# Transformer block with gated linear attention, convolution and mixture of experts

A Trainium2 kernel in Tile, and a series of changes to it. Each change is traced through the code, then its result is given.

The kernel runs one block over 256 tokens of width 1024. Projection weights stream by DMA through a ring of `NB` = 12 blocks, are split into high and low float32r parts, and are multiplied in three passes into PSUM, while the table `todo` places the attention, convolution and router steps between the weight blocks. The attention scales queries and keys by exponentials of gate sums that restart every 64 tokens, so that scores come from plain matmuls in blocks of 128 tokens. The expert part loops over 16 groups of four experts: eight first-layer units fill a `pa` tile, `act` gates it, four second-layer units fill the next one, and `combine` adds the result to `total`. Tiles of one pool tag share slots, and every access is ordered after the earlier accesses of the same data on which it depends.

## The inputs

The reference program's inputs, by name, type and shape:

~~~text
x: float32 [1, 256, 1024]
c: float32 [1, 1024]
mod_w: float32 [1, 1024, 6144]
mod_b: float32 [1, 6144]
norm1_g: float32 [1, 1024]
w_in: float32 [1, 1024, 8208]
gate_w2: float32 [1, 16, 512]
gate_b: float32 [1, 512]
gla_norm_g: float32 [1, 1024]
conv_w: float32 [1, 3, 1024]
w_gla_out: float32 [1, 1024, 1024]
w_conv_out: float32 [1, 1024, 1024]
w_out: float32 [1, 1024, 1024]
norm2_g: float32 [1, 1024]
router_group_w: float32 [1, 1024, 8]
router_group_b: float32 [1, 8]
router_expert_w: float32 [1, 1024, 64]
router_expert_b: float32 [1, 64]
expert_w1: float32 [1, 64, 1024, 512]
expert_w3: float32 [1, 64, 1024, 512]
expert_w2: float32 [1, 64, 512, 1024]
final_norm_g: float32 [1024]
~~~

## The kernel

This version passes the check below. Parts that the changes do not touch are left out, as marked.

~~~python
from contextlib import ExitStack
import concourse.bass as bass
import concourse.tile as tile
from concourse import mybir
from concourse._compat import with_exitstack
F32 = mybir.dt.float32
F32R = mybir.dt.float32r
BF = mybir.dt.bfloat16
I32 = mybir.dt.int32
U32 = mybir.dt.uint32
AF = mybir.ActivationFunctionType
OP = mybir.AluOpType
AX = mybir.AxisListType
D = 1024
KT = 8
TOK = 256
TT = 2
H = 4
NE = 64
CAP = 32
EPG = 4
NGRP = NE // EPG
NU = 12
NOV = 15
LASTC = ((0, 512), (512, 256), (768, 128), (896, 128))
LASTN = (2, 2, 4, 4)
NB = 12
WARM = 4
FAR = 8192.0
START = (2, 2, 0, 2, 8)
XS = 38
MODS = (16, 17, 18, 19, 22, 26, 27, 28, 31, 33, 34, 35, 37, 39, 41, 43, 45, 47, 49, 51, 52, 53, 54, 55, 56, 57, 58,
        59, 60, 61, 62, 63)
LA = 5
SPLIT = ("T6", "T7", "T3")
EPS = 1e-6
CB, CN1, CN2, CGG, CCW, CGB, NCOL = 0, 48, 56, 64, 72, 96, 100
class Halves:
    def __init__(self, *parts):
        self.parts = parts
    def rearrange(self, *a, b):
        self.view = [p.rearrange("p (b k) -> p b k", b=b // 2) for p in self.parts]
        return self
    def __getitem__(self, i):
        return self.view[i[1] // 2][:, i[1] % 2, i[2]]
class Stream:
    def __init__(self, nc, pool, ring, blocks, units):
        self.nc, self.pool, self.ring, self.blocks, self.units = nc, pool, ring, blocks, units
        self.nb, self.at, self.last = 0, {}, {}
        self.tiles, self.tags, self.n = {}, {}, 0
    def bfree(self, i):
        if self.nb < len(self.blocks):
            key, src = self.blocks[self.nb]
            self.nb += 1
            self.at[key] = i
            self.nc.sync.dma_start(self.ring[:, i], src)
            return
        if i // 4 not in self.last:
            self.last[i // 4] = self.units[self.n]
            self.n += 1
            key = self.last[i // 4][0]
            self.tiles[key], self.tags[key] = self.slot(i // 4), i // 4
        j = i % 4
        self.nc.sync.dma_start(self.ring[:, i], self.last[i // 4][1][0][1][:, 1024 * j:1024 * j + 1024])
    def block(self, *key):
        return self.ring[:, self.at[key]]
    def bdone(self, *key):
        self.bfree(self.at.pop(key))
    def slot(self, tag):
        if isinstance(tag, Halves):
            return tag
        if isinstance(tag, int):
            return self.ring[:, 4 * tag:4 * tag + 4].rearrange("p a b -> p (a b)")
        return self.pool.tile([128, 4096], F32, name="unit", tag=tag)
    def free(self, tag):
# ... lines 76 to 85 left out
        for dst, src in pieces:
            self.nc.sync.dma_start(dst(t), src)
    def done(self, key, keep=False):
        tag = self.tags.pop(key)
        del self.tiles[key]
        if not keep and not isinstance(tag, Halves):
            self.free(tag)
        return tag
@with_exitstack
def trunk_kernel(ctx: ExitStack, tc: tile.TileContext, xT: bass.AP, c: bass.AP, modw: bass.AP,
# ... lines 96 to 99 left out
    V, S, T, G = nc.vector, nc.scalar, nc.tensor, nc.gpsimd
    sm = ctx.enter_context(tc.tile_pool(name="sm", bufs=1))
    big = ctx.enter_context(tc.tile_pool(name="big", bufs=1))
    pm = ctx.enter_context(tc.tile_pool(name="pm", bufs=1, space=bass.MemoryType.PSUM))
    pz_cm = tc.tile_pool(name="pz", bufs=1, space=bass.MemoryType.PSUM)
# ... lines 105 to 108 left out
    def mt(*shape):
        i = mring[rot["m"] % len(mring)]
        rot["m"] += 1
        return pm.tile([128, *(shape or (512,))], F32, name="m", tag=f"M{i}")
    def zt(*shape):
        i = rot["z"] % 4
        rot["z"] += 1
        return pz.tile([128, *(shape or (2, TOK))], F32, name="z", tag=f"Z{i}")
    def bcast_rows(ap, n):
        return bass.AP(tensor=ap.tensor, offset=ap.offset, ap=[[0, 128], [1, n]])
    def fl(t):
        return t.rearrange("p a b -> p (a b)")
# ... lines 121 to 152 left out
    ring = big.tile([128, NB, 1024], F32, name="ring", tag="R")
    st = Stream(nc, big, ring, blocks, units)
    def unit(*u):
        return st.tiles[u].rearrange("p (b k) -> p b k", b=4)
    xt = big.tile([128, 4, 1024], F32, name="xt", tag="T5")
    cB, scr = xt[:, 2], xt[:, 3]
    xres = xt[:, 0:2].rearrange("p a (k t) -> p (a k) t", t=TOK)
    e11 = big.tile([128, 4096], F32, name="e11", tag="T11")
# ... lines 161 to 164 left out
    colt = sm.tile([128, NCOL], F32, name="colt")
# ... lines 166 to 171 left out
    gt2 = sm.tile([128, 1024], F32, name="gt")
    wrt = gt2[:, 0:576].rearrange("p (k e) -> p k e", k=KT)
    rbt = gt2[:, 576:648]
    for i in range(NB):
        st.bfree(i)
    G.iota(jp, pattern=[[1, 128]], base=0, channel_multiplier=-1)
    onesb = sm.tile([128, 128], BF, name="onesb")
    V.memset(onesb, 1.0)
    cold = zt(512)
    def start_warm(i):
        for _ in range(START[i]):
            T.matmul(cold, onesb, onesb[:, None, :].to_broadcast([128, 4, 128]), start=True, stop=True)
    start_warm(0)
    onesf = sm.tile([128, 128], F32, name="onesf")
    V.memset(onesf, 1.0)
    epsc = sm.tile([128, 1], F32, name="epsc")
    V.memset(epsc, EPS)
    onec = onesf[:, 0:1]
    ident = sm.tile([128, 128], F32, name="ident")
    V.tensor_scalar(ident, jp, 0.0, None, op0=OP.is_equal)
    cmask = sm.tile([128, 128], I32, name="cmask")
    V.tensor_scalar(cmask, jp, 0.0, None, op0=OP.is_ge)
    tri = sm.tile([128, 128], BF, name="tri")
    V.tensor_scalar(tri, jp, 0.0, None, op0=OP.is_gt)
    trif = sm.tile([128, 128], BF, name="trif")
    V.scalar_tensor_tensor(trif, ident, -FAR, tri, op0=OP.mult, op1=OP.add)
    io = sm.tile([128, 128], F32, name="io")
    G.iota(io, pattern=[[1, 128]], base=0, channel_multiplier=0, allow_small_or_imprecise_dtypes=True)
    iof = sm.tile([128, CAP], F32, name="iof")
    V.tensor_scalar(iof, io[:, :CAP], FAR, None, op0=OP.subtract)
    iog = sm.tile([128, NGRP + 4], F32, name="iog")
    G.iota(iog, pattern=[[128, NGRP + 4]], base=0, channel_multiplier=0,
           allow_small_or_imprecise_dtypes=True)
    G.memset(smask, 1.0)
    G.memset(smask.rearrange("p (c t) -> p c t", t=64)[:, :, 0:1], 0.0)
    P1 = sm.tile([128, 2, TT, 128], F32, name="P1")
    G.memset(P1, 0.0)
    for h in range(H):
        G.memset(P1[32 * h:32 * h + 1, h // 2, h % 2], 1.0)
    scr2 = sm.tile([128, 256], F32, name="scr2")
    modc = sm.tile([128, 48], F32, name="modc")
    dum = sm.tile([128, 1], F32, name="dum")
    def mod_blk(i, b):
        V.scalar_tensor_tensor(scr, st.block("m", i, b), 1.0, cB, op0=OP.mult, op1=OP.mult,
                               accum_out=modc[:, 4 * i + b:4 * i + b + 1])
        st.bdone("m", i, b)
    def mod_add(i):
        s = slice(4 * i, 4 * i + 4)
        V.tensor_add(modc[:, s], modc[:, s], colt[:, CB + 4 * i:CB + 4 * i + 4])
    t8 = big.tile([128, 2, 2048], F32, name="t8", tag="T8")
    xnt, hf = (t8[:, i].rearrange("p (k t) -> p k t", k=KT) for i in range(2))
    A1 = sm.tile([128, KT], F32, name="A1")
    hhl = big.tile([128, 2, KT, TOK], F32R, name="hhl", tag="T4")
    hl = (hhl[:, 0], hhl[:, 1])
    b1 = sm.tile([128, KT], F32, name="b1")
    ngb = sm.tile([128, H], F32, name="ngb")
    def xnorm(k):
        V.tensor_mul(xnt[:, k], xres[:, k], rstd1 if k else pr1[:, :TOK])
    def mods(k):
        for i in range(2):
            mod_blk(2 * (k // 4) + i, k % 4)
    def h_mod(k):
        i, b = k // 4, k % 4
        S.activation(A1[:, k:k + 1], modc[:, 8 * i + b:8 * i + b + 1], AF.Identity,
                     scale=colt[:, CN1 + k:CN1 + k + 1], bias=b1[:, k:k + 1])
        sh = modc[:, 8 * i + 4 + b:8 * i + 5 + b]
        S.activation(sh, sh, AF.Identity, bias=colt[:, CB + 8 * i + 4 + b:CB + 8 * i + 5 + b])
        S.activation(hf[:, k], xnt[:, k], AF.Identity, scale=A1[:, k:k + 1], bias=sh)
        S.copy(hl[0][:, k], hf[:, k])
    def h_lo(k):
        V.tensor_sub(hl[1][:, k], hf[:, k], hl[0][:, k].bitcast(F32))
# ... lines 243 to 263 left out
    rc = sm.tile([128, TT], F32, name="rc")
# ... lines 265 to 273 left out
    spt = [big.tile([128, 2, 2, 1024], F32R, name="sp", tag=t) for t in SPLIT]
    def sp_slot(b):
        p = b // 2
        return p % 3 if p <= XS else (p - XS - 1) % 2
    def sp(b):
        return spt[sp_slot(b)][:, b % 2]
    def split_h(b):
        if b >= len(items):
            return
        kind, n, i = items[b]
        S.copy(sp(b)[:, 0], st.block("w", n, i))
    def split_l(b):
        if b >= len(items):
            return
        kind, n, i = items[b]
        t = sp(b)
        V.tensor_sub(t[:, 1], st.block("w", n, i), t[:, 0].bitcast(F32))
        st.bdone("w", n, i)
    PASSES = ((0, 0), (0, 1), (1, 0))
    def mm_blk(b, ps, rhs, k0=0, k1=KT, clear=True):
        t = sp(b).rearrange("p s (k m) -> p s k m", k=KT)
        for k in range(k0, k1):
            for n, (ws, rs) in enumerate(PASSES):
                T.matmul(ps, t[:, ws, k], rhs[rs][:, k], start=(clear and k == 0 and n == 0),
                         stop=(k == KT - 1 and n == 2), skip_group_check=True)
    def mm_qk(b, kk):
        t = sp(b).rearrange("p s (h m) -> p s h m", h=2 * H)
        for n, (ws, rs) in enumerate(PASSES):
            for h in range(2 * H):
                pb = (pq, pk)[h // H][h % H // 2]
                T.matmul(pb[:, h % 2], t[:, ws, h], hl[rs][:, kk],
                         start=(kk == 0 and h % 2 == 0 and n == 0),
                         stop=(kk == KT - 1 and h % 2 == 1 and n == 2), skip_group_check=True)
    def mm_v(b, kk, pv):
        t = sp(b)
        for n, (ws, rs) in enumerate(PASSES):
            for tt in range(TT):
                for hh in range(2):
                    T.matmul(pv[tt][hh], hl[rs][:, kk, 128 * tt:128 * tt + 128],
                             t[:, ws, 512 * hh:512 * hh + 512],
                             start=(kk == 0 and n == 0), stop=(kk == 7 and n == 2))
    def prep(b):
        k = b // 2
        split_h(b)
        if b % 2 == 0:
# ... lines 319 to 327 left out
            if k == 0:
                S.copy(rstd1, pr1[:, :TOK])
                xnorm(1)
    def small_loads():
        S.dma_start(wgt, wgd)
        S.dma_start(gw2t, gw2)
    def late_loads():
        S.dma_start(wrt, wr)
        S.dma_start(rbt, bcast_rows(rb, 72))
    L = {}
    t9 = big.tile([128, 4, 1024], F32, name="t9", tag="T9")
    gb = big.tile([128, 4, H, TOK], F32, name="gb", tag="T10")
    la, bb, eq, ek = (t9[:, i].rearrange("p (h t) -> p h t", h=H) for i in range(4))
    L["sr"], L["osq"] = (t9[:, 2 * i:2 * i + 2].rearrange("p a (k t) -> p (a k) t", t=TOK) for i in range(2))
    L["v"] = t8[:, 0].rearrange("p (t d) -> p t d", t=2)
    L["o"] = gb[:, 2:4].rearrange("p a h t -> p (a h) t")
    wE, qx, kx = gb[:, 0, 0:2].rearrange("p h t -> p (h t)"), gb[:, 1], gb[:, 3]
    wE = wE.rearrange("p (a t) -> p a t", t=64)
    kd, qd = (gb[:, 2].rearrange("p h t -> p (h t)")[:, 512 * i:512 * i + 512].rearrange("p (h t) -> p h t", h=H)
              for i in range(2))
    decay = sm.tile([128, 2, H], F32, name="decay")
    def half(t, c):
        return t.rearrange("p h (a c t) -> p (h a) c t", c=2, t=64)[:, :, c]
    def gate0():
        ps = zt(512)
        for k in range(KT):
            j = k % 4
            T.matmul(ps[32 * j:32 * j + 32, :TOK], wgt[:, k], hf[:, k], start=(k < 4), stop=(k >= 4))
        L["pg"] = ps
    def gate0b():
        S.copy(gdt, L["pg"][:, :TOK])
    def gate1(i):
        ps = zt()
        for j in range(2):
            h = 2 * i + j
            T.matmul(ps[:, j], gw2t[:, 128 * h:128 * h + 128], gdt, start=True, stop=True)
        L["pg", i] = ps
        rot["z"] += i
    def gate_abs():
        for h in range(H):
            S.activation(bb[:, h], L["pg", h // 2][:, h % 2], AF.Abs, bias=colt[:, CGB + h:CGB + h + 1])
    def gate_min():
        for h in range(H):
            S.activation(la[:, h], L["pg", h // 2][:, h % 2], AF.Relu, bias=ngb[:, h:h + 1], scale=-1.0)
    def gate2():
        S.activation(bb, bb, AF.Exp, scale=-1.0)
    def gate3():
        S.activation(bb, bb, AF.Ln, bias=onec)
    def gate4():
        V.tensor_add(la, la, bb)
        V.tensor_tensor_scan(fl(bb), smask, fl(la), 0.0, op0=OP.mult, op1=OP.add)
    def gate5():
        V.tensor_sub(wE, half(bb, 0)[:, :, 63:64].to_broadcast([128, 8, 64]), half(bb, 0))
    def gate6():
        for d, sg in ((ek, -1.0), (eq, 1.0)):
            S.activation(half(d, 0), wE, AF.Exp, scale=sg / 16)
            S.activation(half(d, 1), half(bb, 1), AF.Exp, scale=-sg / 16)
        for c in range(2):
            S.activation(decay[:, c], bb[:, :, 64 * c + 127], AF.Exp, scale=-1.0 / 16)
    def gla_setup():
        g2 = big.tile([128, 4, 1024], F32, name="gc", tag="T11")
        L["at0"] = g2[:, 0].rearrange("p (h i) -> p h i", h=H)
        L["at1"] = g2[:, 1, 0:512].rearrange("p (h i) -> p h i", h=H)
        G.memset(L["at0"][:, :, 0:128], 0.0)
        G.memset(L["at1"], 0.0)
    def gla_far():
        for d, x, c, o in ((kd, kx, 0, 0), (qd, qx, 1, 128)):
            V.tensor_mul(d, x[:, :, o:o + 128], decay[:, c, :, None].to_broadcast([128, H, 128]))
    def gla_attn():
        L["pa"] = []
        a, b = slice(0, 128), slice(128, 256)
        for k, q in ((kx[:, :, a], qx[:, :, a]), (kx[:, :, b], qx[:, :, b]), (kd, qd)):
            ps = mt(H, 128)
            for h in range(H):
                if k is kd:
                    T.matmul(ps[:, h], k[:, h], q[:, h], start=True, stop=True)
                    continue
                T.matmul(ps[0:64, h, 0:64], k[:, h, 0:64], q[:, h, 0:64], start=True, stop=True, skip_group_check=True)
                T.matmul(ps[:, h, 64:128], k[:, h], q[:, h, 64:128], start=True, stop=True, skip_group_check=True)
            L["pa"].append(ps)
    def gla_near(tt):
        t, ps = (L["at0"][:, :, 0:128], L["at1"])[tt], L["pa"][tt]
        for n, c in ((64, 0), (128, 64)):
            V.copy_predicated(t[:n, :, c:c + 64], cmask[:n, None, c:c + 64].to_broadcast([n, H, 64]), ps[:n, :, c:c + 64])
    def gla_cross():
        S.copy(L["at0"][:, :, 128:256], L["pa"][2])
    def gla_o(h):
        ps = mt(2, TOK)
        vt = L["v"]
        for a in range(2):
            f = 256 * h + 128 * a
            T.matmul(ps[:, a], vt[:, 0, f:f + 128], L["at0"][:, h], start=(a == 0), stop=False, skip_group_check=True)
            T.matmul(ps[:, a, 128:256], vt[:, 1, f:f + 128], L["at1"][:, h], start=False, stop=(a == 1),
                     skip_group_check=True)
        L["po", h] = ps
    def gla_o2(h):
        S.copy(L["o"][:, 2 * h:2 * h + 2], L["po", h])
        S.activation(L["osq"][:, 2 * h:2 * h + 2], L["po", h], AF.Square)
    def gla_ss():
        ps = mt()
        for a in range(2):
            for h in range(H):
                T.matmul(ps[32 * h:32 * h + 32, :TOK], onesf[:, :32], L["osq"][:, 2 * h + a],
                         start=(a == 0), stop=(a == 1))
        L["pr"] = ps
    def gla_ss2():
        S.activation(scr2, L["pr"][:, :TOK], AF.Sqrt, bias=epsc, scale=1.0 / 256)
    def gla_ss3():
        V.reciprocal(scr2, scr2)
    def gla_ss4():
        L["rso"] = []
        for h in range(H):
            if h % 2 == 0:
                L["rso"].append(mt(2, TOK))
            T.matmul(L["rso"][h // 2][:, h % 2], P1[:, h // 2, h % 2], scr2, start=True, stop=True)
    def o_norm(h):
        oT = L["o"]
        o = oT[:, 2 * h:2 * h + 2]
        V.tensor_mul(o, o, L["rso"][h // 2][:, h % 2:h % 2 + 1].to_broadcast([128, 2, TOK]))
        for k in (2 * h, 2 * h + 1):
            V.scalar_tensor_tensor(oT[:, k], oT[:, k], colt[:, CGG + k:CGG + k + 1], L["sr"][:, k],
                                   op0=OP.mult, op1=OP.mult)
    def put_h(dst, x, s):
        S.copy(dst[:, 0, s], x)
    def put_l(dst, x, s):
        V.tensor_sub(dst[:, 1, s], x, dst[:, 0, s].bitcast(F32))
    def o_split(h, f):
        if f is put_h and h == 0:
            L["ohl"] = big.tile([128, 2, KT, TOK], F32R, name="ohl", tag="T11")
        f(L["ohl"], L["o"][:, 2 * h:2 * h + 2], slice(2 * h, 2 * h + 2))
    def conv_tap0(s):
        for k in range(s.start, s.stop):
            S.activation(cu1[:, k], cu0[:, k], AF.Identity, scale=colt[:, CCW + 16 + k:CCW + 17 + k])
    def conv_taps(s):
        for k in range(s.start, s.stop):
            u, t = cu0[:, k], cu1[:, k]
            for j in (1, 0):
                d = 2 - j
                V.scalar_tensor_tensor(t[:, d:], u[:, :TOK - d], colt[:, CCW + 8 * j + k:CCW + 8 * j + k + 1],
                                       t[:, d:], op0=OP.mult, op1=OP.add)
    todo = {}
    def at(i, f, *a):
        todo.setdefault(i, []).append((f, a))
    def first(i, f, *a):
        todo.setdefault((i, "first"), []).append((f, a))
    def pre(i, f, *a):
        todo.setdefault((i, "pre"), []).append((f, a))
    at(8, small_loads)
    at(14, late_loads)
    first(15, lambda: v_evac())
    at(16, gate0)
    first(17, gate0b)
    at(17, gate1, 0)
    at(17, gate1, 1)
    first(18, gate_abs)
    pre(18, gate_min)
    first(19, gate2)
    first(20, gate3)
    at(20, gate4)
    at(21, gate5)
    first(22, gate6)
    at(23, lambda: k_evac(0))
    at(24, lambda: k_evac(1))
    at(25, lambda: q_evac())
    at(25, gla_setup)
    at(26, gla_far)
    at(40, st.free, "T12")
    at(27, gla_attn)
    first(28, gla_cross)
    pre(29, gla_near, 0)
    pre(29, gla_near, 1)
    at(33, gla_o, 0)
    at(33, gla_o, 1)
    first(34, gla_o2, 0)
    first(34, gla_o2, 1)
    at(34, gla_o, 2)
    at(34, gla_o, 3)
    first(35, gla_o2, 2)
    first(35, gla_o2, 3)
    at(36, gla_ss)
    first(37, gla_ss2)
    pre(38, gla_ss3)
    at(39, gla_ss4)
    for h in range(H):
# ... lines 512 to 517 left out
            if i == 3:
                at(b, mod_add, m)
    A2 = sm.tile([128, KT], F32, name="A2")
    B2 = modc[:, 24:32]
    rconst = sm.tile([128, 72], F32, name="rconst")
    ssq = sm.tile([128, TT, 5], F32, name="ssq")
    r8 = xt[:, 1]
    def pre_router():
        V.scalar_tensor_tensor(A2, modc[:, 32:40], 1.0, colt[:, CN2:CN2 + 8], op0=OP.add, op1=OP.mult)
        ps = mt()
        for k in range(KT):
            T.matmul(ps[:, :72], B2[:, k:k + 1].to_broadcast([128, 128]), wrt[:, k],
                     start=(k == 0), stop=(k == KT - 1))
        V.tensor_add(rconst, ps[:, :72], rbt)
        V.tensor_mul(wrt, wrt, A2[:, :, None].to_broadcast([128, KT, 72]))
        S.activation(dum, epsc, AF.Sqrt)
    at(74, pre_router)
    def x1_out(k, ps):
        V.scalar_tensor_tensor(xres[:, k], ps, modc[:, 16 + k:17 + k], xres[:, k], op0=OP.mult, op1=OP.add)
    def x1_logits(k, pt):
        for tt in range(TT):
            T.transpose(pt(tt), xres[:, k, 128 * tt:128 * tt + 128], ident)
        for tt in range(TT):
            s = slice(128 * tt, 128 * tt + 128)
            T.matmul(L["pl"][:, tt, :72], xres[:, k, s], wrt[:, k], start=(k == 0 and tt == 0),
                     stop=(k == 7), skip_group_check=True)
    def x1_stats(q):
        pt = mt(TT, 2, 128)
        for j in range(2):
            x1_logits(2 * q + j, lambda tt: pt[:, tt, j])
        for tt in range(TT):
            S.activation(scr2, fl(pt[:, tt]), AF.Square, accum_out=ssq[:, tt, q:q + 1])
        acc4 = L["acc"].rearrange("p t (q d) -> p t q d", q=4)
        S.copy(acc4[:, :, q], pt.rearrange("p t j d -> p t (j d)"))
    def x1_stat(k):
        pt = [mt(128) for _ in range(TT)]
        x1_logits(k, lambda tt: pt[tt])
        c = slice(128 * k, 128 * k + 128)
        V.tensor_copy(L["acc"][:, 1, c], pt[1])
        S.activation(scr2[:, 0:128], pt[0], AF.Square, accum_out=ssq[:, 0, k - 3:k - 2])
        V.scalar_tensor_tensor(scr2[:, 128:256], L["acc"][:, 1, c], 1.0, L["acc"][:, 1, c], op0=OP.mult, op1=OP.mult,
                               accum_out=ssq[:, 1, k - 3:k - 2])
        S.copy(L["acc"][:, 0, c], pt[0])
    pv = [[zt(512) for _ in range(2)] for _ in range(TT)]
    pk, pq = ([pm.tile([128, 2, TOK], F32, name="m", tag=f"M{2 * j + i}") for i in range(2)] for j in range(2))
# ... lines 563 to 565 left out
    def c_evac(s, ps):
        S.copy(cu0[:, s], ps)
    def q_evac():
        for j in range(2):
            V.scalar_tensor_tensor(qx[:, 2 * j:2 * j + 2], pq[j], 128.0 ** -0.5, eq[:, 2 * j:2 * j + 2],
                                   op0=OP.mult, op1=OP.mult)
    def k_evac(j):
        s = slice(2 * j, 2 * j + 2)
        V.tensor_mul(kx[:, s], pk[j], ek[:, s])
    def b_evac(q, ps):
        if q == 0:
            L["chl"] = big.tile([128, 2, KT, TOK], F32R, name="chl", tag="T9")
        x = cu1[:, 2 * q:2 * q + 2]
        V.tensor_mul(x, x, ps)
    def b_high(q):
        s = slice(2 * q, 2 * q + 2)
        put_h(L["chl"], cu1[:, s], s)
    def b_low(q):
        s = slice(2 * q, 2 * q + 2)
        put_l(L["chl"], cu1[:, s], s)
        if q == 3:
            st.free("T10")
    def v_evac():
        for hh in range(2):
            for tt in range(TT):
                (V.tensor_copy if tt else S.copy)(L["v"][:, tt, 512 * hh:512 * hh + 512], pv[tt][hh])
    def r_evac(q, ps):
        S.activation(L["sr"][:, 2 * q:2 * q + 2], ps, AF.Silu)
    def evac(b, kind, n, i, ps):
# ... lines 595 to 617 left out
        elif kind in "ag":
            if kind == "a" and q == 0:
                L["sg"] = big.tile([128, 2, KT, TOK], F32, name="sg", tag="T8")
# ... lines 621 to 625 left out
        elif kind == "C":
            if q == 0:
                L["yhl"] = big.tile([128, 2, KT, TOK], F32R, name="yhl", tag="T4")
# ... lines 629 to 642 left out
    def o_setup():
        wk = big.tile([128, 2, TT, D], F32, name="wk", tag="T8")
        L["acc"], L["sum"] = wk[:, 0], wk[:, 1]
        st.free(Halves(xt[:, 2:4].rearrange("p a b -> p (a b)"), wk[:, 1].rearrange("p a b -> p (a b)")))
        L["pl"] = mt(2, 128)
        mring.remove((rot["m"] - 1) % 4)
        rot["m"] = 0
    def run(b):
        for f, a in todo.pop(b, []):
            f(*a)
# ... lines 653 to 704 left out
    rs = sm.tile([128, 4], F32, name="rs")
    std = sm.tile([128, TT], F32, name="std")
# ... lines 707 to 710 left out
    def scratch(*shape):
        n = 1
        for d in shape:
            n *= d
        t = r8[:, o[0]:o[0] + n]
        o[0] += n
        assert o[0] <= 1024
        if len(shape) == 2:
            t = t.rearrange("p (a b) -> p a b", a=shape[0])
        return t
# ... lines 721 to 724 left out
    OO = sm.tile([128, 2, 2, 64], BF, name="OO")
# ... lines 726 to 733 left out
    def keep_warm(n):
        for _ in range(n):
            T.matmul(warm, ident, xres[:, 0:2].rearrange("p k t -> p (k t)"), start=True, stop=True)
    warm = zt(512)
    rank = sm.tile([128, 2, 2], F32, name="rank")
    dst = sm.tile([128, 2, 2], F32, name="dst")
    dov = sm.tile([128, 2, 2], F32, name="dov")
    wt = sm.tile([128, 2, 2], F32, name="wt")
    dg = sm.tile([128, 4, NGRP], F32, name="dg")
    dgo = sm.tile([128, 4, 4], F32, name="dgo")
    ebi = sm.tile([128, 3, 16], I32, name="ebi")
# ... lines 745 to 772 left out
    def places():
        V.tensor_scalar(dst, ei[:, :, 0:2], float(CAP), None, op0=OP.mult)
        for tt in range(TT):
            for k in range(2):
                V.scalar_tensor_tensor(prr[:, tt, k], pc[:, tt], FAR, OO[:, tt, k], op0=OP.add, op1=OP.mult,
                                       accum_out=rank[:, tt, k:k + 1])
        V.tensor_add(dst, dst, rank)
        V.tensor_scalar(big8, rank, float(CAP), 8192.0, op0=OP.is_ge, op1=OP.mult)
        V.tensor_add(dst, dst, big8)
        S.copy(cnt, pc[:, 2])
    pz_cm.__exit__(None, None, None)
    pa = ctx.enter_context(tc.tile_pool(name="pa", bufs=2, space=bass.MemoryType.PSUM))
# ... lines 785 to 801 left out
    def overflow_tables():
        V.tensor_scalar(xb, cnt, float(CAP), None, op0=OP.is_gt)
        for m in range(2, 8):
            V.scalar_tensor_tensor(xb, cnt, float(CAP * m), xb, op0=OP.is_gt, op1=OP.add)
        V.tensor_tensor_scan(incl, onesf[:, :64], xb, 0.0, op0=OP.mult, op1=OP.add)
        V.tensor_sub(excl, incl, xb)
        for k, ot in enumerate((O1, O2)):
            for tt in range(TT):
                V.scalar_tensor_tensor(pr[:, tt], excl, 1.0, ot[:, tt], op0=OP.mult, op1=OP.mult,
                                       accum_out=ovs[:, tt, k:k + 1])
        V.scalar_tensor_tensor(dov, ovs, float(CAP), rank, op0=OP.mult, op1=OP.add)
        V.tensor_scalar(big8, rank, float(CAP), 8192.0, op0=OP.is_lt, op1=OP.mult)
        V.scalar_tensor_tensor(dov, dov, -float(CAP), big8, op0=OP.add, op1=OP.add)
        V.tensor_sub(dgo, dov.rearrange("p t k -> p (t k)")[:, :, None].to_broadcast([128, 4, 4]),
                     iog[:, None, 0:4].to_broadcast([128, 4, 4]))
        cmp = xt[:, 0, 0:NOV * 64].rearrange("p (b e) -> p b e", b=NOV)
        V.tensor_tensor(cmp, incl[:, None, :].to_broadcast([128, NOV, 64]),
                        io[:, :NOV, None].to_broadcast([128, NOV, 64]), op=OP.is_le)
        V.memset(ebi, 0)
        ef = fl(pr)[:, 0:NOV]
        V.tensor_reduce(ef, cmp, axis=AX.X, op=OP.add)
        V.tensor_scalar(ebi[:, 0, :NOV], ef, float(NE - 1), None, op0=OP.min)
        V.tensor_scalar(ebi[:, 1, :NOV], ebi[:, 0, :NOV], 2, None, op0=OP.arith_shift_right)
        V.tensor_scalar(ebi[:, 2, :NOV], ebi[:, 0, :NOV], 3, None, op0=OP.bitwise_and)
        V.tensor_copy(ebi[:, 0, 15:16], incl[:, 63:64])
    Pm = scr2.rearrange("p (t s) -> p t s", t=TT)
    gt, gT = gt2[:, 0:512], gt2[:, 512:1024].rearrange("p (f s) -> p f s", f=4)
    X = {}
    def slots(key, d, i):
        for k in range(2):
            for tt in range(TT):
                V.tensor_scalar(P1[:, k, tt], io, d[:, 2 * tt + k, i:i + 1], None, op0=OP.is_equal)
        V.tensor_add(Pm, P1[:, 0], P1[:, 1])
    def gather_part(xg, i, split=False):
        if split:
            ps = [mt(128) for _ in range(2)]
# ... lines 838 to 844 left out
        for j in range(2):
            k = 2 * i + j
            if i % 2 == 0:
                S.activation(xg[:, k], ps[j], AF.Identity, bias=B2[:, k:k + 1], scale=A2[:, k:k + 1])
            else:
                V.tensor_scalar(xg[:, k], ps[j], A2[:, k:k + 1], B2[:, k:k + 1], op0=OP.mult, op1=OP.add)
    def gather(key, i):
        X[key] = X["xg"][i % 2]
        for q in range(4):
            gather_part(X[key], q)
    def slot_weights(key):
        for tt in range(TT):
            V.tensor_scalar(P1[:, 1, tt], P1[:, 1, tt], wt[:, tt, 1:2], None, op0=OP.mult)
            V.scalar_tensor_tensor(P1[:, 0, tt], P1[:, 0, tt], wt[:, tt, 0:1], P1[:, 1, tt],
                                   op0=OP.mult, op1=OP.add)
        ps = mt(TT, 128)
        for tt in range(TT):
            T.transpose(ps[:, tt], P1[:, 0, tt], ident)
        pwt = sm.tile([128, TT, 128], F32, name="pwt", bufs=2)
        S.copy(pwt, ps)
        X["w", key] = pwt
    def tile_mm(ps, lhsT, w, first, last):
        for hh in range(2):
            for j in range(EPG):
                T.matmul(ps[32 * j:32 * j + 32, 512 * hh:512 * hh + 512], lhsT[:, 32 * j:32 * j + 32],
                         w[:, j, 512 * hh:512 * hh + 512], start=first, stop=last)
    def l1_unit(ps, key, u, w):
        tile_mm(ps, X[key][:, u], w, u == 0, u == KT - 1)
    def act(ps):
        S.activation(gt, ps[:, 0:512], AF.Silu)
        V.tensor_mul(gt, gt, ps[:, 512:1024])
        p = mt(4, 128)
        for f in range(4):
            T.transpose(p[:, f], gt[:, 128 * f:128 * f + 128], ident)
        S.copy(gT, p)
    def l2_unit(ps, f, w):
        tile_mm(ps, gT[:, f], w, f == 0, f == 3)
    def evac_y(ps, c0=0, c1=D):
        V.tensor_mul(X["y"][:, c0:c1], ps[:, c0:c1], X["g2r"][:, c0:c1])
    def combine(key, c0=0, c1=D):
        pwt = X["w", key]
        for c in range(c0, c1, 512):
            w = min(512, c1 - c)
            s = slice(c, c + w)
            for tt in range(TT):
                ps = mt()
                T.matmul(ps[:, :w], pwt[:, tt], X["y"][:, s], start=True, stop=True)
                if key == 0:
                    V.tensor_copy(total[:, tt, s], ps[:, :w])
                else:
                    V.tensor_add(total[:, tt, s], total[:, tt, s], ps[:, :w])
    V.tensor_tensor(Pm.rearrange("p t (j s) -> p t j s", j=EPG), pc[:, 0:2, 0:EPG, None].to_broadcast([128, TT, EPG, CAP]),
                    iof[:, None, None, :].to_broadcast([128, TT, EPG, CAP]), op=OP.is_equal)
    places()
    X["xg"] = [xt[:, i].rearrange("p (k s) -> p k s", k=KT) for i in range(2)]
    X["y"], X["g2r"] = xt[:, 2], xt[:, 3]
    X[0] = X["xg"][0]
    def after_start():
        V.tensor_sub(dg, dst.rearrange("p t k -> p (t k)")[:, :, None].to_broadcast([128, 4, NGRP]),
                     iog[:, None, 0:NGRP].to_broadcast([128, 4, NGRP]))
        for k in range(2):
            for tt in range(TT):
                V.tensor_scalar(P1[:, k, tt], io, dst[:, tt, k:k + 1], None, op0=OP.is_equal)
        weights()
        S.activation(dum, epsc, AF.Silu)
    def gate2_rows():
        for hh in range(2):
            p = mt(4, 128)
            for k in range(4):
                cc = 40 + 4 * hh + k
                T.transpose(p[:, k], modc[:, cc:cc + 1].to_broadcast([128, 128]), ident)
            S.copy(X["g2r"][:, 512 * hh:512 * hh + 512], fl(p))
    def overflow(tag):
        n = nc.values_load(ebi[0:1, 0, 15:16], min_val=0, max_val=NOV)
        rows = ew.rearrange("g u p (j d) -> (g u p) j d", j=EPG)
        with tc.If(n > 0):
            for og in range(4):
                with tc.If(n > 4 * og):
# ... lines 923 to 928 left out
                    def load(u):
                        t = st.slot(tag).rearrange("p (j d) -> p j d", j=EPG)
                        for j in range(EPG):
                            hi, lo = regs[min(j, nb - 1)]
                            G.dma_start(t[:, j:j + 1], rows[bass.ds(hi * (NU * 128) + u * 128, 128),
                                                                 bass.ds(lo, 1)])
                        return t
# ... lines 936 to 938 left out
                    ps = pa.tile([128, D], F32, name="a")
# ... lines 940 to 942 left out
                    ps = pa.tile([128, D], F32, name="a")
                    for f in range(4):
                        l2_unit(ps, f, load(KT + f))
                    evac_y(ps)
                    combine("o")
    OVG = NGRP - 3
    fgr = acc[:, 0]
    sq = acc[:, 1]
    def final_gain():
        for hh in range(2):
            p = mt()
            T.matmul(p, onesf[0:1, :], sq[0:1, 512 * hh:512 * hh + 512], start=True, stop=True)
            S.copy(fgr[:, 512 * hh:512 * hh + 512], p)
    def next_inputs(g):
        slots(g, dg, g)
        gather(g, g)
        slot_weights(g)
    for g in range(NGRP):
        if g == OVG:
            combine(g - 1)
            held = st.done(("e", g - 1, NU - 1), keep=True)
            overflow(held)
            next_inputs(g)
            st.free(held)
        ps = pa.tile([128, D], F32, name="a")
        for u in range(KT):
            if g == 0 and u < 4:
                gather_part(X[0], u, u == 0)
            if g == last and u == 0:
                for tt in range(TT):
                    V.scalar_tensor_tensor(total[:, tt], acc[:, tt], std[:, tt:tt + 1], total[:, tt],
                                           op0=OP.mult, op1=OP.add)
                S.dma_start(sq[0:1, :], bass.AP(tensor=fg.tensor, offset=fg.offset, ap=[[D, 1], [1, D]]))
            if g == last and u == 5:
                final_gain()
            l1_unit(ps, g, u, unit("e", g, u))
            st.done(("e", g, u))
            if g == 0 and u == 3:
                after_start()
            if u == 2 and g > 0 and g != OVG:
                combine(g - 1)
            if u == 4 and 0 < g < last and g + 1 != OVG:
                next_inputs(g + 1)
        act(ps)
        if g == 0:
            overflow_tables()
        ps = pa.tile([128, D], F32, name="a")
        if g < last:
            for f in range(4):
                l2_unit(ps, f, unit("e", g, KT + f))
                if g == 0 and f == 1:
                    slot_weights(0)
                    gate2_rows()
                if not (g + 1 == OVG and f == 3):
                    st.done(("e", g, KT + f))
            if g == 0:
                next_inputs(1)
            evac_y(ps)
    S.activation(dum, epsc, AF.Sqrt)
    def last_mm(c0, cw, w, f):
        for j in range(EPG):
            T.matmul(ps[32 * j:32 * j + 32, c0:c0 + cw], gT[:, f, 32 * j:32 * j + 32], w[:, j],
                     start=(f == 0), stop=(f == 3), skip_group_check=True)
    def last_part(n, tail=False):
        c0, cw = LASTC[n]
        evac_y(ps, c0, c0 + cw)
        combine(last, c0, c0 + cw)
        for tt in range(TT):
            a = total[:, tt, c0:c0 + cw]
            if tail and tt == 1:
                V.scalar_tensor_tensor(sq[:, c0:c0 + cw], a, 1.0, a, op0=OP.mult, op1=OP.mult,
                                       accum_out=ssq[:, tt, n:n + 1])
            else:
                S.activation(sq[:, c0:c0 + cw], a, AF.Square, accum_out=ssq[:, tt, n:n + 1])
    def last_weigh(n):
        c0, cw = LASTC[n]
        V.tensor_mul(total[:, :, c0:c0 + cw], total[:, :, c0:c0 + cw], fgr[:, None, c0:c0 + cw].to_broadcast([128, TT, cw]))
    for u in range(2):
        w = st.tiles["e", last, KT + u].rearrange("p (f j c) -> p f j c", f=2, j=EPG)
        for f in range(2):
            last_mm(0, 512, w[:, f], 2 * u + f)
    last_part(0)
    w = st.tiles["e", last, KT + 2].rearrange("p (f j c) -> p f j c", f=4, j=EPG)
    for f in range(4):
        last_mm(512, 256, w[:, f], f)
    last_weigh(0)
    last_part(1)
    w = st.tiles["e", last, KT + 3].rearrange("p (h f j c) -> p h f j c", h=2, f=4, j=EPG)
    for f in range(4):
        last_mm(768, 128, w[:, 0, f], f)
    last_weigh(1)
    last_part(2)
    for f in range(4):
        last_mm(896, 128, w[:, 1, f], f)
    last_weigh(2)
    last_part(3, True)
    V.tensor_reduce(rs[:, 2:4], ssq[:, :, 0:4], axis=AX.X, op=OP.add)
    S.activation(rs[:, 0:2], rs[:, 2:4], AF.Sqrt, bias=epsc, scale=1.0 / D)
    last_weigh(3)
    V.reciprocal(rs[:, 0:2], rs[:, 0:2])
    lo, hi = slice(0, 512), slice(512, D)
    V.tensor_scalar(total[:, 0, lo], total[:, 0, lo], rs[:, 0:1], None, op0=OP.mult)
    nc.sync.dma_start(out[0:128, lo], total[:, 0, lo])
    S.activation(total[:, 1, lo], total[:, 1, lo], AF.Copy, scale=rs[:, 1:2])
    S.dma_start(out[128:256, lo], total[:, 1, lo])
    for tt in range(TT):
        V.tensor_scalar(total[:, tt, hi], total[:, tt, hi], rs[:, tt:tt + 1], None, op0=OP.mult)
        nc.sync.dma_start(out[128 * tt:128 * tt + 128, hi], total[:, tt, hi])
_INS = ["xT", "c", "modw", "cols", "win", "wgd", "gw2", "wr", "rb", "fg", "ew", "el"]
def layouts(inp):
    import numpy as np
    a = {k: np.asarray(v) for k, v in inp.items()}
    def col(v):
        return v.reshape(-1, 128).T
    def fm(w):
        return w.reshape(KT, 128, 4, 128).transpose(1, 2, 0, 3).reshape(128, 4096)
    units = [(1, 0), (0, 0), (1, 1), (0, 1)] + [(ch, i) for ch in (2, 3, 4, 5) for i in range(2)]
    mw = a["mod_w"][0].reshape(D, 6, 2, 4, 128).transpose(1, 2, 4, 3, 0)
    mods = [mw[u].reshape(128, 4096) for u in units]
    modw = np.stack(mods)
    mb = a["mod_b"][0].reshape(6, 2, 512)
    mb = np.concatenate([mb[u] for u in units])
    cols = np.concatenate([col(mb), col(a["norm1_g"][0]), col(a["norm2_g"][0]), col(a["gla_norm_g"][0]),
                           col(a["conv_w"][0]), col(a["gate_b"][0])], axis=1)
    w = a["w_in"][0]
    win = [w[512 * i:512 * i + 512, 1024:2048].reshape(4, 128, D).transpose(1, 0, 2).reshape(128, 4096)
           for i in range(2)]
    win += [w[512 * i:512 * i + 512, 0:1024].reshape(4, 128, D).transpose(1, 0, 2).reshape(128, 4096)
            for i in range(2)]
    for base in (2064, 4112, 5136, 3088, 6160, 7184):
        win += [fm(w[:, base + 512 * i:base + 512 * i + 512]) for i in range(2)]
    for n in ("w_gla_out", "w_conv_out", "w_out"):
        win += [fm(a[n][0][:, 512 * i:512 * i + 512]) for i in range(2)]
    w13 = np.concatenate([a["expert_w1"][0], a["expert_w3"][0]], axis=2).reshape(NGRP, EPG, KT, 128, 1024)
    w2 = a["expert_w2"][0].reshape(NGRP, EPG, 4, 128, 1024)
    ew = np.concatenate([w13, w2], axis=2).transpose(0, 2, 3, 1, 4).reshape(NGRP, NU, 128, 4096)
    tail = a["expert_w2"][0, NE - EPG:].reshape(EPG, 4, 128, D).transpose(2, 1, 0, 3)
    el = [tail[:, 0:2, :, 0:512], tail[:, 2:4, :, 0:512], tail[..., 512:768],
          tail[..., 768:].reshape(128, 4, EPG, 2, 128).transpose(0, 3, 1, 2, 4)]
    rw = np.concatenate([a["router_group_w"][0], a["router_expert_w"][0]], axis=1)
    return {
        "xT": a["x"][0].T.reshape(KT, 128, TOK).transpose(1, 0, 2).reshape(128, KT, TOK),
        "c": a["c"][0],
        "modw": modw, "cols": cols, "win": np.stack(win),
        "wgd": np.pad(w[:, 2048:2064].reshape(KT, 128, 16).transpose(1, 0, 2), ((0, 0), (0, 0), (0, 16))),
        "gw2": np.tile(np.pad(a["gate_w2"][0], ((0, 16), (0, 0))), (4, 1)),
        "wr": rw.reshape(KT, 128, 72).transpose(1, 0, 2),
        "rb": np.concatenate([a["router_group_b"][0], a["router_expert_b"][0]]),
        "fg": a["final_norm_g"], "ew": ew, "el": np.stack([e.reshape(128, 4096) for e in el]),
    }
def kernel(**inputs):
# ... lines 1094 to 1098 left out
    for name, a in layouts(inputs).items():
        a = np.ascontiguousarray(a)
        arrays[f"in_{name}_dram"] = a
        args[name] = nc.dram_tensor(f"in_{name}_dram", a.shape, mybir.dt.from_np(a.dtype), kind="ExternalInput").ap()
    res = nc.dram_tensor("out_0_dram", (TOK, D), F32, kind="ExternalOutput").ap()
# ... lines 1104 to 1108 left out
~~~

## The check

Each version is built for the chip and then run in the instruction-level simulator with its race detector on. The run must end, and the outputs must be finite and agree with the reference within bounds. A version can fail by a data race (a PSUM bank conflict among them), a semaphore race, a deadlock, NaN or inf, wrong values, a read of memory that it has not written, or a refusal by the build. The simulator fills memory that was never written with NaN and refuses most reads of bytes that still belong to an earlier tile. Tile gives a tile its slot at its first write; tiles of one tag take their slots in the order in which the code first writes them, while other ready work may be reordered; a deadlock over slots is found when the kernel is built.

## Change 1, to the kernel above

~~~diff
--- before.py
+++ after.py
@@ -399,16 +399,11 @@
         for k, q in ((kx[:, :, a], qx[:, :, a]), (kx[:, :, b], qx[:, :, b]), (kd, qd)):
             ps = mt(H, 128)
             for h in range(H):
-                if k is kd:
-                    T.matmul(ps[:, h], k[:, h], q[:, h], start=True, stop=True)
-                    continue
-                T.matmul(ps[0:64, h, 0:64], k[:, h, 0:64], q[:, h, 0:64], start=True, stop=True, skip_group_check=True)
-                T.matmul(ps[:, h, 64:128], k[:, h], q[:, h, 64:128], start=True, stop=True, skip_group_check=True)
+                T.matmul(ps[:, h], k[:, h], q[:, h], start=True, stop=True)
             L["pa"].append(ps)
     def gla_near(tt):
-        t, ps = (L["at0"][:, :, 0:128], L["at1"])[tt], L["pa"][tt]
-        for n, c in ((64, 0), (128, 64)):
-            V.copy_predicated(t[:n, :, c:c + 64], cmask[:n, None, c:c + 64].to_broadcast([n, H, 64]), ps[:n, :, c:c + 64])
+        V.copy_predicated((L["at0"][:, :, 0:128], L["at1"])[tt], cmask[:, None, :].to_broadcast([128, H, 128]),
+                          L["pa"][tt])
     def gla_cross():
         S.copy(L["at0"][:, :, 128:256], L["pa"][2])
     def gla_o(h):
~~~

The change computes the two diagonal blocks of the `gla_attn` scores with one full 128 by 128 matmul per head and copies each with a single `copy_predicated` under the whole `cmask`. Two things are to be checked: whether `cmask` is zero wherever `gla_near` now reads scores it did not read before, and whether four `start=True` matmuls in one bank leave each other's finished columns intact.

`jp` holds column minus partition, and `cmask` is one where `jp` is at least 0. The newly read scores lie on partitions 64 to 127 of columns 0 to 63, where `jp` runs from -127 to -1, so the mask is zero and `at0` and `at1` keep the zeros of `gla_setup`. Each head writes its own 128 of the bank's 512 columns. The Trainium skill's page on PSUM states that a starting matmul clears written bits, not data, so finished columns stay.

What decides is the arithmetic of the new quadrant. `gate6` gives its keys exp(+`bb`/16) and its queries exp(+`wE`/16). In every other block one factor is at most 1; here both grow. `bb` sums an unbounded softplus over 64 tokens, so the combined exponent spans up to 127 tokens, while fp32 ends near exp(88.7).

Finite factors multiply past what fp32 holds, and infinity minus infinity leaves NaN in `ps`, an `m` tile. `cmask` would keep it out of `at0` and `at1`; the simulator rejects it in `ps`, which `gla_near` reads whole.

Verdict: it produces NaN or inf.

Result: the version produced NaN or inf.

~~~text
NonfiniteError: m_997 has 21 nan elements, 0.03204345703125%
~~~

## Change 2, to the kernel above

This one passes the check and is taken as given; a later change starts from it.

~~~diff
--- before.py
+++ after.py
@@ -23,7 +23,7 @@
 NU = 12
 NOV = 15
 LASTC = ((0, 512), (512, 256), (768, 128), (896, 128))
-LASTN = (2, 2, 4, 4)
+LASTN = (1, 2, 2, 4)
 NB = 12
 WARM = 4
 FAR = 8192.0
~~~

## Change 3, on top of change 2

~~~diff
--- before.py
+++ after.py
@@ -345,7 +345,7 @@
     wE = wE.rearrange("p (a t) -> p a t", t=64)
     kd, qd = (gb[:, 2].rearrange("p h t -> p (h t)")[:, 512 * i:512 * i + 512].rearrange("p (h t) -> p h t", h=H)
               for i in range(2))
-    decay = sm.tile([128, 2, H], F32, name="decay")
+    decay = sm.tile([128, 4, H], F32, name="decay")
     def half(t, c):
         return t.rearrange("p h (a c t) -> p (h a) c t", c=2, t=64)[:, :, c]
     def gate0():
@@ -402,8 +402,9 @@
                 if k is kd:
                     T.matmul(ps[:, h], k[:, h], q[:, h], start=True, stop=True)
                     continue
-                T.matmul(ps[0:64, h, 0:64], k[:, h, 0:64], q[:, h, 0:64], start=True, stop=True, skip_group_check=True)
-                T.matmul(ps[:, h, 64:128], k[:, h], q[:, h, 64:128], start=True, stop=True, skip_group_check=True)
+                T.matmul(ps[0:64, h], k[:, h, 0:64], q[:, h], start=True, stop=True, skip_group_check=True)
+                T.matmul(ps[64:128, h, 64:128], k[:, h, 64:128], q[:, h, 64:128], start=True, stop=True,
+                         skip_group_check=True)
             L["pa"].append(ps)
     def gla_near(tt):
         t, ps = (L["at0"][:, :, 0:128], L["at1"])[tt], L["pa"][tt]
~~~

The change redivides the diagonal `gla_attn` products by output partitions, 0 to 63 over all columns and 64 to 127 over the last 64, and enlarges `decay` to four rows. Two things are to be checked: whether the two matmuls write every element of `ps` that `gla_near` reads, and whether no code reads a row of `decay` that `gate6` leaves unwritten.

`gla_near` reads two blocks of `ps`: partitions 0 to 63 of columns 0 to 63, and partitions 0 to 127 of columns 64 to 127. The first matmul has 64 stationary columns, so `ps[0:64, h]` receives keys 0 to 63 against all 128 queries. The second fills `ps[64:128, h, 64:128]`. Both blocks are covered. Partitions 64 to 127 of columns 0 to 63 stay unwritten, and neither `copy_predicated` reads them; `at0` and `at1` hold the memset zeros of `gla_setup` there.

The two outputs lie in different quadrants of one bank. By the Trainium skill's page on PSUM, a start clears written bits, not data, and only in the quadrants that its matmul writes. Each element is written once without accumulation, so the other heads' columns stay intact. `gla_cross` reads the third tile, which the `kd` branch still writes whole.

`gate6` writes `decay[:, c]` for `c` in `range(2)`, rows 0 and 1. `gla_far` reads `decay[:, c, :, None]` with `c` equal to 0 for `kd` and 1 for `qd`. Rows 2 and 3 are allocated, and no printed line reads them.

Verdict: it passes the check.

Result: the version passed the check.

## Change 4, to the kernel above

This one passes the check and is taken as given; a later change starts from it.

~~~diff
--- before.py
+++ after.py
@@ -524,14 +524,17 @@
     r8 = xt[:, 1]
     def pre_router():
         V.scalar_tensor_tensor(A2, modc[:, 32:40], 1.0, colt[:, CN2:CN2 + 8], op0=OP.add, op1=OP.mult)
-        ps = mt()
-        for k in range(KT):
-            T.matmul(ps[:, :72], B2[:, k:k + 1].to_broadcast([128, 128]), wrt[:, k],
-                     start=(k == 0), stop=(k == KT - 1))
-        V.tensor_add(rconst, ps[:, :72], rbt)
+        t = scr[:, 0:576].rearrange("p (e k) -> p e k", k=KT)
+        V.tensor_mul(t, wrt.rearrange("p k e -> p e k"), B2[:, None, :].to_broadcast([128, 72, KT]))
+        V.tensor_reduce(rconst, t, axis=AX.X, op=OP.add)
         V.tensor_mul(wrt, wrt, A2[:, :, None].to_broadcast([128, KT, 72]))
         S.activation(dum, epsc, AF.Sqrt)
+    def router_const():
+        ps = mt()
+        T.matmul(ps[:, :72], onesf, rconst, start=True, stop=True)
+        V.tensor_add(rconst, ps[:, :72], rbt)
     at(74, pre_router)
+    at(77, router_const)
     def x1_out(k, ps):
         V.scalar_tensor_tensor(xres[:, k], ps, modc[:, 16 + k:17 + k], xres[:, k], op0=OP.mult, op1=OP.add)
     def x1_logits(k, pt):
@@ -870,7 +873,13 @@
                          w[:, j, 512 * hh:512 * hh + 512], start=first, stop=last)
     def l1_unit(ps, key, u, w):
         tile_mm(ps, X[key][:, u], w, u == 0, u == KT - 1)
-    def act(ps):
+    def unread(n):
+        p = mt()
+        for _ in range(n):
+            T.matmul(p, onesb, onesb[:, None, :].to_broadcast([128, 4, 128]), start=True, stop=True)
+    def act(ps, fill=0):
+        if fill:
+            unread(fill)
         S.activation(gt, ps[:, 0:512], AF.Silu)
         V.tensor_mul(gt, gt, ps[:, 512:1024])
         p = mt(4, 128)
~~~

## Change 5, on top of change 4

This one passes the check and is taken as given; later changes start from it.

~~~diff
--- before.py
+++ after.py
@@ -23,13 +23,13 @@
 NU = 12
 NOV = 15
 LASTC = ((0, 512), (512, 256), (768, 128), (896, 128))
-LASTN = (2, 2, 4, 4)
+LASTN = (1, 2, 2, 4)
 NB = 12
 WARM = 4
 FAR = 8192.0
 START = (2, 2, 0, 2, 8)
 XS = 38
-MODS = (16, 17, 18, 19, 22, 26, 27, 28, 31, 33, 34, 35, 37, 39, 41, 43, 45, 47, 49, 51, 52, 53, 54, 55, 56, 57, 58,
+MODS = (16, 17, 18, 19, 22, 26, 28, 29, 30, 33, 34, 35, 37, 39, 41, 43, 45, 47, 49, 51, 52, 53, 54, 55, 56, 57, 58,
         59, 60, 61, 62, 63)
 LA = 5
 SPLIT = ("T6", "T7", "T3")
@@ -205,9 +205,6 @@
     G.memset(smask, 1.0)
     G.memset(smask.rearrange("p (c t) -> p c t", t=64)[:, :, 0:1], 0.0)
     P1 = sm.tile([128, 2, TT, 128], F32, name="P1")
-    G.memset(P1, 0.0)
-    for h in range(H):
-        G.memset(P1[32 * h:32 * h + 1, h // 2, h % 2], 1.0)
     scr2 = sm.tile([128, 256], F32, name="scr2")
     modc = sm.tile([128, 48], F32, name="modc")
     dum = sm.tile([128, 1], F32, name="dum")
@@ -345,7 +342,7 @@
     wE = wE.rearrange("p (a t) -> p a t", t=64)
     kd, qd = (gb[:, 2].rearrange("p h t -> p (h t)")[:, 512 * i:512 * i + 512].rearrange("p (h t) -> p h t", h=H)
               for i in range(2))
-    decay = sm.tile([128, 2, H], F32, name="decay")
+    decay = sm.tile([128, 4, H], F32, name="decay")
     def half(t, c):
         return t.rearrange("p h (a c t) -> p (h a) c t", c=2, t=64)[:, :, c]
     def gate0():
@@ -402,8 +399,9 @@
                 if k is kd:
                     T.matmul(ps[:, h], k[:, h], q[:, h], start=True, stop=True)
                     continue
-                T.matmul(ps[0:64, h, 0:64], k[:, h, 0:64], q[:, h, 0:64], start=True, stop=True, skip_group_check=True)
-                T.matmul(ps[:, h, 64:128], k[:, h], q[:, h, 64:128], start=True, stop=True, skip_group_check=True)
+                T.matmul(ps[0:64, h], k[:, h, 0:64], q[:, h], start=True, stop=True, skip_group_check=True)
+                T.matmul(ps[64:128, h, 64:128], k[:, h, 64:128], q[:, h, 64:128], start=True, stop=True,
+                         skip_group_check=True)
             L["pa"].append(ps)
     def gla_near(tt):
         t, ps = (L["at0"][:, :, 0:128], L["at1"])[tt], L["pa"][tt]
@@ -435,15 +433,14 @@
     def gla_ss3():
         V.reciprocal(scr2, scr2)
     def gla_ss4():
-        L["rso"] = []
+        L["rso"] = [mt(TOK) for _ in range(H)]
         for h in range(H):
-            if h % 2 == 0:
-                L["rso"].append(mt(2, TOK))
-            T.matmul(L["rso"][h // 2][:, h % 2], P1[:, h // 2, h % 2], scr2, start=True, stop=True)
+            r = slice(32 * h, 32 * h + 1)
+            T.matmul(L["rso"][h], onesf[r], scr2[r], start=True, stop=True)
     def o_norm(h):
         oT = L["o"]
         o = oT[:, 2 * h:2 * h + 2]
-        V.tensor_mul(o, o, L["rso"][h // 2][:, h % 2:h % 2 + 1].to_broadcast([128, 2, TOK]))
+        V.tensor_mul(o, o, L["rso"][h][:, None, :].to_broadcast([128, 2, TOK]))
         for k in (2 * h, 2 * h + 1):
             V.scalar_tensor_tensor(oT[:, k], oT[:, k], colt[:, CGG + k:CGG + k + 1], L["sr"][:, k],
                                    op0=OP.mult, op1=OP.mult)
@@ -490,12 +487,12 @@
     at(24, lambda: k_evac(1))
     at(25, lambda: q_evac())
     at(25, gla_setup)
-    at(26, gla_far)
+    at(27, gla_far)
     at(40, st.free, "T12")
-    at(27, gla_attn)
-    first(28, gla_cross)
-    pre(29, gla_near, 0)
-    pre(29, gla_near, 1)
+    at(29, gla_attn)
+    first(31, gla_cross)
+    pre(31, gla_near, 0)
+    pre(31, gla_near, 1)
     at(33, gla_o, 0)
     at(33, gla_o, 1)
     first(34, gla_o2, 0)
@@ -985,6 +982,8 @@
             if g == last and u == 5:
                 final_gain()
             l1_unit(ps, g, u, unit("e", g, u))
+            if g == last and u == 6:
+                unread(5)
             st.done(("e", g, u))
             if g == 0 and u == 3:
                 after_start()
@@ -992,7 +991,7 @@
                 combine(g - 1)
             if u == 4 and 0 < g < last and g + 1 != OVG:
                 next_inputs(g + 1)
-        act(ps)
+        act(ps, 3 if g == last else 0)
         if g == 0:
             overflow_tables()
         ps = pa.tile([128, D], F32, name="a")
~~~

## Change 6, on top of change 5

~~~diff
--- before.py
+++ after.py
@@ -1007,55 +1007,70 @@
                 next_inputs(1)
             evac_y(ps)
     S.activation(dum, epsc, AF.Sqrt)
-    def last_mm(c0, cw, w, f):
+    ps2 = pa.tile([128, D], F32, name="a")
+    LASTP = (ps[:, 0:512], ps[:, 512:768], ps2[:, 0:128], ps2[:, 512:640])
+    sq1 = X["xg"][(last + 1) % 2].rearrange("p k s -> p (k s)")
+    def last_mm(n, w, f):
         for j in range(EPG):
-            T.matmul(ps[32 * j:32 * j + 32, c0:c0 + cw], gT[:, f, 32 * j:32 * j + 32], w[:, j],
+            T.matmul(LASTP[n][32 * j:32 * j + 32], gT[:, f, 32 * j:32 * j + 32], w[:, j],
                      start=(f == 0), stop=(f == 3), skip_group_check=True)
-    def last_part(n, tail=False):
+    def last_evac(n):
+        s = slice(LASTC[n][0], sum(LASTC[n]))
+        V.tensor_mul(X["y"][:, s], LASTP[n], X["g2r"][:, s])
+    def last_sums(n):
         c0, cw = LASTC[n]
-        evac_y(ps, c0, c0 + cw)
         combine(last, c0, c0 + cw)
         for tt in range(TT):
             a = total[:, tt, c0:c0 + cw]
-            if tail and tt == 1:
-                V.scalar_tensor_tensor(sq[:, c0:c0 + cw], a, 1.0, a, op0=OP.mult, op1=OP.mult,
+            if n == 3 and tt == 1:
+                V.scalar_tensor_tensor(sq1[:, 0:cw], a, 1.0, a, op0=OP.mult, op1=OP.mult,
                                        accum_out=ssq[:, tt, n:n + 1])
             else:
                 S.activation(sq[:, c0:c0 + cw], a, AF.Square, accum_out=ssq[:, tt, n:n + 1])
-    def last_weigh(n):
-        c0, cw = LASTC[n]
-        V.tensor_mul(total[:, :, c0:c0 + cw], total[:, :, c0:c0 + cw], fgr[:, None, c0:c0 + cw].to_broadcast([128, TT, cw]))
+    def last_weigh(c0, cw, t0=0, t1=TT):
+        t = total[:, t0:t1, c0:c0 + cw]
+        V.tensor_mul(t, t, fgr[:, None, c0:c0 + cw].to_broadcast([128, t1 - t0, cw]))
     for u in range(2):
         w = st.tiles["e", last, KT + u].rearrange("p (f j c) -> p f j c", f=2, j=EPG)
         for f in range(2):
-            last_mm(0, 512, w[:, f], 2 * u + f)
-    last_part(0)
+            last_mm(0, w[:, f], 2 * u + f)
+    last_evac(0)
+    last_sums(0)
     w = st.tiles["e", last, KT + 2].rearrange("p (f j c) -> p f j c", f=4, j=EPG)
     for f in range(4):
-        last_mm(512, 256, w[:, f], f)
-    last_weigh(0)
-    last_part(1)
+        last_mm(1, w[:, f], f)
+    last_evac(1)
+    last_weigh(0, 512, 0, 1)
+    last_sums(1)
+    last_weigh(0, 512, 1, 2)
     w = st.tiles["e", last, KT + 3].rearrange("p (h f j c) -> p h f j c", h=2, f=4, j=EPG)
-    for f in range(4):
-        last_mm(768, 128, w[:, 0, f], f)
-    last_weigh(1)
-    last_part(2)
-    for f in range(4):
-        last_mm(896, 128, w[:, 1, f], f)
-    last_weigh(2)
-    last_part(3, True)
+    for n in (2, 3):
+        for f in range(4):
+            last_mm(n, w[:, n - 2, f], f)
+        if n == 2:
+            last_evac(2)
+    last_weigh(512, 256)
+    last_evac(3)
+    last_sums(2)
+    last_sums(3)
     V.tensor_reduce(rs[:, 2:4], ssq[:, :, 0:4], axis=AX.X, op=OP.add)
     S.activation(rs[:, 0:2], rs[:, 2:4], AF.Sqrt, bias=epsc, scale=1.0 / D)
-    last_weigh(3)
+    last_weigh(768, 256, 0, 1)
     V.reciprocal(rs[:, 0:2], rs[:, 0:2])
-    lo, hi = slice(0, 512), slice(512, D)
-    V.tensor_scalar(total[:, 0, lo], total[:, 0, lo], rs[:, 0:1], None, op0=OP.mult)
-    nc.sync.dma_start(out[0:128, lo], total[:, 0, lo])
-    S.activation(total[:, 1, lo], total[:, 1, lo], AF.Copy, scale=rs[:, 1:2])
-    S.dma_start(out[128:256, lo], total[:, 1, lo])
-    for tt in range(TT):
-        V.tensor_scalar(total[:, tt, hi], total[:, tt, hi], rs[:, tt:tt + 1], None, op0=OP.mult)
-        nc.sync.dma_start(out[128 * tt:128 * tt + 128, hi], total[:, tt, hi])
+    def put(e, q, tt, c0, c1):
+        t, r = total[:, tt, c0:c1], rs[:, tt:tt + 1]
+        if e is S:
+            S.activation(t, t, AF.Copy, scale=r)
+        elif c0 == 768:
+            V.scalar_tensor_tensor(t, t, r, fgr[:, c0:c1], op0=OP.mult, op1=OP.mult)
+        else:
+            V.tensor_scalar(t, t, r, None, op0=OP.mult)
+        q.dma_start(out[128 * tt:128 * tt + 128, c0:c1], t)
+    put(V, nc.sync, 0, 0, 512)
+    put(S, S, 1, 0, 512)
+    put(V, nc.sync, 0, 512, 1024)
+    put(S, S, 1, 512, 768)
+    put(V, nc.sync, 1, 768, 1024)
 _INS = ["xT", "c", "modw", "cols", "win", "wgd", "gw2", "wr", "rb", "fg", "ew", "el"]
 def layouts(inp):
     import numpy as np
~~~

The change spreads the last group's output columns over `ps` and a new `ps2`, separates evacuation from sums, and rewrites the final scaling and stores with `put`. Two things are to be checked: whether every part of `total` is multiplied by `fgr` exactly once, after its squares are taken, and whether `ps2` and `sq1` take over memory whose earlier contents are no longer needed.

`last_sums(n)` takes the squares of part n. Columns 0 to 511 are weighed by `last_weigh(0, 512, 0, 1)` and `last_weigh(0, 512, 1, 2)`, both after `last_sums(0)`. Columns 512 to 767 follow `last_sums(1)` in `last_weigh(512, 256)`. For columns 768 to 1023, `last_weigh(768, 256, 0, 1)` serves token half 0 after `last_sums(3)`, and half 1 meets `fgr` only in the `c0 == 768` branch of `put(V, nc.sync, 1, 768, 1024)`. The other four puts scale by `r` alone. Each element meets `fgr` once, after its square, and the five puts store both halves completely.

`pa` has `bufs=2`. `ps` takes one slot, and `ps2`, first written by `last_mm` with n = 2, can take the other: the tiles before `ps` have been read out, the second-layer tile of group `last - 1` by its `evac_y`, and the last group's first-layer tile by `act`, which reads both halves. `last_mm` needs `gT`, which is made from those reads, so no circle forms.

`sq1` is the `X["xg"]` half of index `(last + 1) % 2`. `gather(last, last)` filled the other half. This one fed group `last - 1`, whose `l1_unit` matmuls come earlier, and no further gather follows.

Verdict: it passes the check.

Result: the version passed the check.
